# A change to a kernel

A Trainium2 kernel in Tile. Each change is traced through the code before it is run; then its result is given, and at the end why.

## The inputs

From the reference program:

~~~python
D_MODEL = 1024
BATCH = 1
SEQ = 256
DEPTH = 2
CTX_LEN = 256
GRID_W = 64
N_MIXERS = 4
Q_BLOCK = 128
ROPE_THETA = 10000.0
NORM_EPS = 1e-6
N_MOD = 9
D_FF = 2816
NEG_INF = -1e30
DA_QK_DIM = 64
DA_HEADS = D_MODEL // (2 * DA_QK_DIM)
DA_V_DIM = 2 * DA_QK_DIM
DA_QKV = 2 * DA_HEADS * 2 * DA_QK_DIM + DA_HEADS * DA_V_DIM
GA_HEAD_DIM = 128
GA_HEADS = D_MODEL // GA_HEAD_DIM
GA_KV_HEADS = 2
MLA_HEADS = 16
MLA_Q_RANK = 256
MLA_KV_RANK = 128
MLA_NOPE_DIM = 64
MLA_ROPE_DIM = 32
MLA_V_DIM = 64
SWA_HEAD_DIM = 64
SWA_HEADS = D_MODEL // SWA_HEAD_DIM
SWA_KV_HEADS = 2
WINDOW = 128
BAND = Q_BLOCK + 2 * WINDOW
DEPTH_2 = 1
HEAD_DIM = 64
DSA_GROUPS = ((128, 1), (512, 4), (2048, 16))
DSA_HEADS_PER_GROUP = 4
DSA_HEADS = DSA_HEADS_PER_GROUP * len(DSA_GROUPS)
MOBA_HEADS = 8
MOBA_BLOCK = 256
MOBA_TOPK = 3
MOBA_Q_CHUNK = 64
D_FF_2 = ((8 * D_MODEL // 3 + 127) // 128) * 128
DSA_WIDTH = DSA_HEADS * HEAD_DIM
MOBA_WIDTH = MOBA_HEADS * HEAD_DIM
EPS = 1e-6
NEG = -1e30
def setup_inputs(seed=0):
    out = dict(first_inputs(seed))
    for name, value in second_inputs(seed + 1).items():
        if name != "x":
            out[name + "_2"] = value
    return out
def setup_inputs(seed=0):
    import zlib
    import numpy as np
    out = dict(_drawn_inputs(seed))
    spreads = {}
    factors = {'da_subln': 4.321,
     'ga_q_norm': 8.0,
     'ga_k_norm': 8.0,
     'norm_ffn1_2': 8.0,
     'norm_mix_2': 8.0,
     'norm_ffn2_2': 23.447,
     'norm_final_2': 8.123}
    for name, (base, spread) in spreads.items():
        noise = np.random.default_rng([zlib.crc32(name.encode()), seed]).standard_normal(out[name].shape)
        drawn = base * np.exp(spread * noise) if base else spread * noise
        out[name] = __import__('jax').numpy.asarray(drawn.astype(out[name].dtype))
    for name, factor in factors.items():
        out[name] = (out[name] * factor).astype(out[name].dtype)
    return out
~~~

## The kernel

This version passes the check below. Parts that the changes do not touch are left out, as marked.

~~~python
from contextlib import ExitStack
import concourse.bass as bass
import concourse.tile as tile
from concourse import mybir
from concourse._compat import with_exitstack
F32 = mybir.dt.float32
F32R = mybir.dt.float32r
AF = mybir.ActivationFunctionType
ALU = mybir.AluOpType
AX = mybir.AxisListType
P = 128
D = 1024
KB = D // P
S = 256
DFF = 2816
NJ = DFF // P
EPS = 1e-6
GA_SCALE = 128.0 ** -0.5
N_RAW = 5
N_WS = 8
N_SCR = 6
N_ARENA = 34
class Split:
    def __init__(self, pool, tag, name, nblk, width):
        self.width = width
        self.kpu = 1024 // width
        n = -(-nblk // self.kpu)
        self.hi = [pool.tile([P, self.kpu, width], F32R, tag=tag, name=f"{name}_h{i}") for i in range(n)]
        self.lo = [pool.tile([P, self.kpu, width], F32R, tag=tag, name=f"{name}_l{i}") for i in range(n)]
    def at(self, which, k, c0=0, c1=None):
        u = (self.hi if which == 0 else self.lo)[k // self.kpu]
        return u[:, k % self.kpu, c0:(self.width if c1 is None else c1)]
class Rec:
    pass
class Order:
    def __init__(self):
        self.todo = []
    def add(self, due, fn):
        self.todo.append((due, len(self.todo), fn))
    def steps(self, due, steps):
        for dt, fn in steps:
            self.add(due + dt, fn)
    def issue(self):
        for _, _, fn in sorted(self.todo, key=lambda x: x[:2]):
            fn()
class Kern:
    def __init__(self, ctx, tc, a):
# ... lines 48 to 50 left out
        ep = lambda **kw: ctx.enter_context(tc.tile_pool(**kw))
# ... lines 52 to 60 left out
    def nm(self, s):
        self.n += 1
        return f"{s}{self.n}"
    def ps(self):
        return self.psp.tile([P, 512], F32, tag="ps", name=self.nm("ps"))
    def unit(self, shape, dt=F32):
        return self.ar.tile(shape, dt, tag="u", name=self.nm("u"))
    def scr(self, shape):
        return self.scrp.tile(shape, F32, tag="scr", name=self.nm("scr"))
    def small(self, n):
        return self.sm.tile([P, n], F32, tag=f"sm{n}", name=self.nm("sm"))
    def asplit(self, nblk, width):
        return Split(self.ar, "u", self.nm("s"), nblk, width)
    def split(self, hi, lo, src):
        self.nc.scalar.activation(hi, src, AF.Copy)
        self.nc.vector.tensor_tensor(lo, src, hi.bitcast(F32), ALU.subtract)
    def split_scaled(self, hi, lo, src, scale):
        self.nc.scalar.activation(hi, src, AF.Copy, scale=scale)
        self.nc.vector.scalar_tensor_tensor(lo, src, scale, hi.bitcast(F32), ALU.mult, ALU.subtract)
    def mm3(self, out, lhi, llo, rhi, rlo, start, stop):
        mm = self.nc.tensor.matmul
        mm(out, lhi, rhi, start=start, stop=False)
        mm(out, lhi, rlo, start=False, stop=False)
        mm(out, llo, rhi, start=False, stop=stop)
    def wdma(self, src, shape):
        raw = self.rawp.tile(shape, F32, tag="raw", name=self.nm("raw"))
        self.nc.sync.dma_start(raw, src)
        return raw
    def wsplit(self, raw, arena=False):
        shape = raw.shape
        if arena:
            hi, lo = self.unit(shape, F32R), self.unit(shape, F32R)
        else:
            hi = self.wsp.tile(shape, F32R, tag="ws", name=self.nm("wh"))
            lo = self.wsp.tile(shape, F32R, tag="ws", name=self.nm("wl"))
        self.split(hi, lo, raw)
        return hi, lo
    def wload(self, src, shape, arena=False):
        return self.wsplit(self.wdma(src, shape), arena)
    def wdma256(self, w, c0):
        return [
            self.wdma(w[512 * x:512 * x + 512, c0:c0 + 256].rearrange("(k p) c -> p k c", p=P), [P, 4, 256])
            for x in range(2)
        ]
    def wcols(self, w, c0, nk=KB):
        return self.wload(w[:, c0:c0 + P].rearrange("(k p) c -> p k c", p=P), [P, nk, P])
    def wrows(self, w, k, arena=False):
        return self.wload(w[k * P:(k + 1) * P, :], [P, D], arena)
    def wpair(self, w, kp, c0, n=512):
        return self.wload(
            w[kp * 256:(kp + 1) * 256, c0:c0 + n].rearrange("(k p) c -> p k c", p=P), [P, 2, n]
        )
    def setup(self):
        nc, a, cp = self.nc, self.a, self.cp
        self.ident = cp.tile([P, P], F32, name="ident")
        nc.sync.dma_start(self.ident, a["k_ident"])
        self.junk = cp.tile([P, 512], mybir.dt.bfloat16, name="junk")
        self.mhalf = cp.tile([P, 1], F32, name="mhalf")
        nc.vector.memset(self.mhalf, -0.5)
        cc = cp.tile([16, P], F32, name="cc")
        nc.sync.dma_start(cc[0:8, :], a["c"].rearrange("b (k p) -> (b k) p", p=P))
        nc.sync.dma_start(cc[8:16, :], a["c_ctx"].rearrange("(k p) -> k p", p=P))
        pt = self.ps()
        nc.tensor.transpose(pt[:, 0:16], cc, self.ident[0:16, 0:16])
        self.sc = cp.tile([P, KB, 32], F32, name="sc")
        nc.vector.memset(self.sc, 0.0)
        nc.scalar.activation(
            self.sc[:, :, 0:2], pt[:, 0:16].rearrange("p (s k) -> p k s", s=2), AF.Silu
        )
        self.adab = [self.cols(a["ada_b"][0].rearrange("(k p) -> k p", p=P), 72, "adab0")]
        self.ng = self.cols(a["norm_g"].rearrange("l n (k p) -> (l n k) p", p=P), 96, "ng")
        self.mods = [cp.tile([P, 72, 2], F32, name=f"mods{i}") for i in range(2)]
        self.amod = [cp.tile([P, 3, 2, KB], F32, name=f"amod{i}") for i in range(2)]
        self.gmod = [cp.tile([P, 3, 2, KB], F32, name=f"gmod{i}") for i in range(2)]
        self.sel = cp.tile([P, 2, 2], F32, name="sel")
        iv = self.ident.rearrange("p (h q r) -> p h q r", h=2, q=2)
        nc.vector.tensor_tensor(self.sel, iv[:, 0, :, 0:2], iv[:, 1, :, 0:2], ALU.add)
    def setup_late(self):
        nc, a, cp = self.nc, self.a, self.cp
        self.adab.append(self.cols(a["ada_b"][1].rearrange("(k p) -> k p", p=P), 72, "adab1"))
        n2 = cp.tile([24, P], F32, name="n2")
        for i, nme in enumerate(("norm_ffn1_2", "norm_mix_2", "norm_ffn2_2")):
            nc.scalar.dma_start(n2[8 * i:8 * i + 8, :], a[nme].rearrange("b (k p) -> (b k) p", p=P))
        self.n2 = self.cols(None, 24, "n2c", rows=n2)
    def cols(self, src, n, name, rows=None):
        nc = self.nc
        if rows is None:
            rows = self.scr([n, P])
            nc.scalar.dma_start(rows, src)
        pt = self.ps()
        nc.tensor.transpose(pt[:, 0:n], rows, self.ident[0:n, 0:n])
        t = self.cp.tile([P, n], F32, name=name)
        nc.vector.tensor_copy(t, pt[:, 0:n])
        return t
    def ada_group(self, i, gi):
        nc = self.nc
        w = self.a["ada_w"][i]
        ng = 4 if gi < 4 else 2
        pm = self.ps()
        for k in range(KB):
            for h in range(ng // 2):
                raw = self.rawp.tile([P, D], F32, tag="raw", name=self.nm("ada"))
# ... lines 163 to 192 left out
    def fill(self, n=1):
        while n and self.pending:
            if next(self.pending[0], self) is self:
                self.pending.pop(0)
            else:
                n -= 1
    def mod_a(self, i, j):
        for s in range(2):
            m = 3 * j + 1
            self.nc.vector.scalar_tensor_tensor(
                self.amod[i][:, j, s, :], self.mods[i][:, m * 8:m * 8 + 8, s], 1.0,
                self.ng[:, (6 * i + 2 * j) * 8:(6 * i + 2 * j) * 8 + 8], ALU.add, ALU.mult,
            )
    def mod_g(self, i, j):
        for s in range(2):
            m = 3 * j + 2
            self.nc.vector.scalar_tensor_tensor(
                self.gmod[i][:, j, s, :], self.mods[i][:, m * 8:m * 8 + 8, s],
                1.0 if j == 1 else 0.5,
                self.ng[:, (6 * i + 2 * j + 1) * 8:(6 * i + 2 * j + 1) * 8 + 8], ALU.mult, ALU.mult,
            )
    def bcast_rows(self, col):
        nc = self.nc
        g = self.unit([P, D])
        for h in range(2):
            pt = self.ps()
            for b in range(4):
                k = 4 * h + b
                nc.tensor.transpose(
                    pt[:, b * P:(b + 1) * P], col[:, k:k + 1].to_broadcast([P, P]), self.ident
                )
            nc.scalar.activation(g[:, h * 512:(h + 1) * 512], pt, AF.Copy)
        return g
    def half_squares(self, src, ss):
        self.nc.scalar.activation(self.junk, src, AF.Square, scale=1.0 / 32, accum_out=ss)
    def rstd(self, ss):
        nc = self.nc
        v, r = self.small(1), self.small(1)
        nc.vector.scalar_tensor_tensor(v, ss[:, 0:1], EPS, ss[:, 1:2], ALU.add, ALU.add)
        nc.gpsimd.tensor_tensor(r, v, self.mhalf, ALU.pow)
        return r
    def rstd_of(self, ss, n, width):
        nc = self.nc
        v = self.small(width)
        nc.vector.tensor_scalar(v, ss, 1.0 / n, EPS, ALU.mult, ALU.add)
        r = self.small(width)
        nc.gpsimd.tensor_tensor(r, v, self.mhalf[:, 0:1].to_broadcast([P, width]), ALU.pow)
        return r
    def gated(self, h, y, g, half):
        nc = self.nc
        st = Rec()
        st.yg = []
        def products(k):
            if k == 0:
                st.ss = self.small(2)
            t = self.scr([P, 512])
            nc.vector.tensor_tensor(t, y[k], g[:, k * 512:(k + 1) * 512], ALU.mult)
            self.half_squares(y[k], st.ss[:, k:k + 1])
            st.yg.append(t)
        def stat():
            st.r = self.rstd(st.ss)
        def add():
            for k in range(2):
                sl = slice(k * 512, (k + 1) * 512)
                nc.vector.scalar_tensor_tensor(h[:, sl], st.yg[k], st.r, h[:, sl], ALU.mult, ALU.add)
        return [(-half, lambda: products(0)), (0.0, lambda: products(1)), (1.6, stat), (2.6, add)], 3.9, 0.6
    def plain(self, h, y, half, w=0.5):
        def add(k):
            sl = slice(k * 512, (k + 1) * 512)
            self.nc.vector.scalar_tensor_tensor(h[:, sl], y[k], w, h[:, sl], ALU.mult, ALU.add)
        return [(-half, lambda: add(0)), (0.0, lambda: add(1))], 0.8, half
    def begin(self, lT, nk, nt, w, tail):
        c = Rec()
        c.lT, c.nk, c.nt, c.w, c.tail = lT, nk, nt, w, tail
        c.y = [None] * nt
        c.ws = {}
        c.done = set()
        return c
    def load_rows(self, c, ks, arena=False):
        for kk in ks:
            c.ws[kk] = self.wrows(c.w, kk, arena)
    def piece(self, c, t, ks, halves=(0, 1)):
        if c.y[t] is None:
            c.y[t] = [self.ps(), self.ps()]
        for hf in halves:
            sl = slice(hf * 512, (hf + 1) * 512)
            for k in ks:
                hi, lo = c.ws[k]
                self.mm3(c.y[t][hf], c.lT.at(0, k, t * P, (t + 1) * P), c.lT.at(1, k, t * P, (t + 1) * P),
                         hi[:, sl], lo[:, sl], k == 0, k == c.nk - 1)
                c.done.add((t, k))
    def contract(self, c, residual, nxt):
        nk, nt, tail = c.nk, c.nt, c.tail
        for k0 in range(0, nk - tail, 2):
            if k0 not in c.ws:
                self.load_rows(c, (k0, k0 + 1))
            for t in range(nt):
                if (t, k0) not in c.done:
                    self.piece(c, t, (k0, k0 + 1))
        ks = range(nk - tail, nk)
        self.load_rows(c, ks, arena=True)
        o = Order()
        step = 0.216 * 6 * tail
        for t in range(nt):
            for hf in range(2):
                o.add(step * (t + hf / 2), lambda t=t, hf=hf: self.piece(c, t, ks, (hf,)))
        done = []
        for t in range(nt):
            steps, took, half = residual(t, c.y[t], step / 2)
            o.steps(step * (t + 1) + 0.2, steps)
            done.append((step * (t + 1) + 0.2 + took, half))
        nxt.enter(o, done, step * nt)
        o.issue()
    def to_features(self, out_hi, out_lo, src, nb, scale=1.0):
        pt = self.ps().rearrange("p (b t) -> p b t", t=P)
        for b in range(nb):
            self.nc.tensor.transpose(pt[:, b, :], src[:, b * P:(b + 1) * P], self.ident)
        self.split_scaled(out_hi, out_lo, pt[:, 0:nb, :], scale)
    def transposed_probs(self, pT, p, t, nk):
        pt = self.ps().rearrange("p (b t) -> p b t", t=P)
        for b in range(nk):
            self.nc.tensor.transpose(pt[:, b, :], p[:, b * P:(b + 1) * P], self.ident)
        sl = slice(t * P, (t + 1) * P)
        self.split(pT[0][:, 0:nk, sl], pT[1][:, 0:nk, sl], pt[:, 0:nk, :])
    def pipeline(self, items, stages, lags):
        for step in range(len(items) + max(x for x in lags if x is not None)):
            for fn, lag in zip(stages, lags):
                if lag is None:
                    fn(step)
                elif 0 <= step - lag < len(items):
                    fn(items[step - lag])
class Phase:
    T = S
    def __init__(self, k):
        self.k = k
        self.nc = k.nc
        self.a = k.a
        self.nt = self.T // P
    def scale(self, s):
        raise NotImplementedError
    def bias(self, s):
        return None
    def stats(self, t, half=0.0):
        k, h = self.k, self.h[t]
        st = Rec()
        def squares(hf):
            if hf == 0:
                st.ss = k.small(2)
            k.half_squares(h[:, hf * 512:(hf + 1) * 512], st.ss[:, hf:hf + 1])
        def rstd():
            st.r = k.rstd(st.ss)
        def rows():
            self.xn[t] = k.unit([P, D])
            for hf in range(2):
                sl = slice(hf * 512, (hf + 1) * 512)
                self.nc.vector.tensor_scalar(self.xn[t][:, sl], h[:, sl], st.r, None, ALU.mult)
        return [(-half, lambda: squares(0)), (0.0, lambda: squares(1)), (1.0, rstd), (1.8, rows)], 2.8
    def turn(self, tiles, blocks):
        nc, k = self.nc, self.k
        w = P * len(tiles)
        s = tiles[0] // 2
        pt = k.ps()[:, 0:len(blocks) * w].rearrange("p (b t) -> p b t", t=w)
        for q, b in enumerate(blocks):
            for x, t in enumerate(tiles):
                nc.tensor.transpose(pt[:, q, x * P:(x + 1) * P], self.xn[t][:, b * P:(b + 1) * P], k.ident)
        A, B = self.scale(s), self.bias(s)
        c0 = tiles[0] * P
        for q, b in enumerate(blocks):
            hi, lo = self.xT.at(0, b, c0, c0 + w), self.xT.at(1, b, c0, c0 + w)
            if B is None:
                k.split_scaled(hi, lo, pt[:, q, :], A[:, b:b + 1])
            else:
                f = k.scr([P, w])
                nc.scalar.activation(f, pt[:, q, :], AF.Identity, scale=A[:, b:b + 1], bias=B[:, b:b + 1])
                nc.vector.tensor_copy(hi, f)
                nc.vector.tensor_tensor(lo, f, hi.bitcast(F32), ALU.subtract)
    def enter(self, o, done, t_end):
        self.xT = self.k.asplit(KB, self.T)
        self.xn = [None] * self.nt
        ready = []
        for t in range(self.nt):
            steps, took = self.stats(t, done[t][1])
            o.steps(done[t][0], steps)
            ready.append(done[t][0] + took)
        self.ready = ready
        if self.T == 512:
            for s in range(2):
                for kk in range(4):
                    o.add(ready[2 * s + 1] + 0.9 * kk,
                          lambda s=s, kk=kk: self.turn((2 * s, 2 * s + 1), (2 * kk, 2 * kk + 1)))
        else:
            for t in range(2):
                for kk in range(2):
                    o.add(ready[t] + 0.9 * kk, lambda t=t, kk=kk: self.turn((t,), range(4 * kk, 4 * kk + 4)))
        self.lead(o, t_end)
    def lead(self, o, t_end):
        pass
    def columns(self, p, w, t0, t1):
        hi, lo = w
        for b in range(KB):
            self.k.mm3(p[:, t0:t1], hi[:, b, :], lo[:, b, :],
                       self.xT.at(0, b, t0, t1), self.xT.at(1, b, t0, t1), b == 0, b == KB - 1)
    def tokens(self, pp, w, kp, tiles, n=512):
        hi, lo = w
        for t in tiles:
            for q in range(2):
                b = 2 * kp + q
                self.k.mm3(pp[t][:, 0:n], self.xT.at(0, b, t * P, (t + 1) * P), self.xT.at(1, b, t * P, (t + 1) * P),
                           hi[:, q, :], lo[:, q, :], b == 0, b == KB - 1)
class Modulated(Phase):
    def __init__(self, k, i, j):
        self.i, self.j = i, j
        super().__init__(k)
    def scale(self, s):
        return self.k.amod[self.i][:, self.j, s, :]
    def bias(self, s):
        m = 3 * self.j
        return self.k.mods[self.i][:, m * 8:m * 8 + 8, s]
    def gates(self):
        self.g = [self.k.bcast_rows(self.k.gmod[self.i][:, self.j, s, :]) for s in range(self.nout // 2)]
    def residual(self, t, y, half):
        return self.k.gated(self.h[t], y, self.g[t // 2], half)
class Ffn:
    def next_pair(self, q, jp):
        k = self.k
        w, c0 = (self.wg, self.wu)[q]
        self.w[q] = [k.wsplit(x) for x in k.wdma256(w, c0 + jp * 256)]
        self.p[q] = [k.ps(), k.ps()]
    def lead(self, o, t_end):
        if self.T == S:
            return self.lead_tokens(o, t_end)
        k = self.k
        self.begun = S
        self.w = [None, None]
        self.p = [[None, None] for _ in range(2)]
        def dma(q):
            if q == 0:
                self.raw = [None, None]
            w, c0 = (self.wg, self.wu)[q]
            self.raw[q] = k.wdma256(w, c0)
        def split(q):
            self.w[q] = [k.wsplit(x) for x in self.raw[q]]
            self.p[q] = [k.ps(), k.ps()]
        for q in range(2):
            o.add(t_end - 10 + q, lambda q=q: dma(q))
            o.add(t_end - 5 + 4 * q, lambda q=q: split(q))
            for c in range(2):
                o.add(t_end + 5.2 * q + 2.6 * c, lambda q=q, c=c: self.half(q, c, 0, S))
    def lead_tokens(self, o, t_end):
        k = self.k
        self.w, self.p = [None, None], [[None, None] for _ in range(2)]
        self.tw, raw, self.tok = {}, {}, {}
        parts = [(0, 0), (0, 1), (1, 0)]
        def dma(jp, q):
            w, c0 = (self.wg, self.wu)[q]
            raw[jp, q] = k.wdma256(w, c0 + jp * 256)
        def split(jp, q):
            self.tw[jp, q] = [k.wsplit(x, arena=jp > 0) for x in raw[jp, q]]
        for n, (jp, q) in enumerate(parts):
            o.add(t_end - 15 + 2.6 * n, lambda jp=jp, q=q: dma(jp, q))
            o.add(t_end - 14 + 2.6 * n, lambda jp=jp, q=q: split(jp, q))
            for t in range(2):
                at = (max(t_end, self.ready[0] + 1.9), self.ready[1] + 1.9)[t]
                o.add(at + 2.6 * n, lambda jp=jp, q=q, t=t: self.token_half(jp, q, t))
    def token_half(self, jp, q, t):
        if q == 0:
            self.tok[jp, t] = self.k.ps()
        p = self.tok[jp, t][:, 256 * q:256 * q + 256]
        for b in range(KB):
            hi, lo = self.tw[jp, q][b // 4]
            self.k.mm3(p, self.xT.at(0, b, t * P, (t + 1) * P), self.xT.at(1, b, t * P, (t + 1) * P),
                       hi[:, b % 4, :], lo[:, b % 4, :], b == 0, b == KB - 1)
    def token_post(self, jp, t):
        k, nc = self.k, self.nc
        p = self.tok[jp, t]
        sg, hf = k.scr([P, 256]), k.scr([P, 256])
        nc.scalar.activation(sg, p[:, 0:256], AF.Silu)
        nc.vector.tensor_tensor(hf, sg, p[:, 256:512], ALU.mult)
        def turn():
            u, b0, sl = 2 * jp // 4, 2 * jp % 4, slice(t * P, (t + 1) * P)
            k.to_features(self.hT.hi[u][:, b0:b0 + 2, sl], self.hT.lo[u][:, b0:b0 + 2, sl], hf, 2)
        return turn
    def half(self, q, c, t0, t1):
        p = self.p[q][c]
        for b in range(KB):
            hi, lo = self.w[q][b // 4]
            cc = slice(c * P, (c + 1) * P)
            self.k.mm3(p[:, t0:t1], hi[:, b % 4, cc], lo[:, b % 4, cc],
                       self.xT.at(0, b, t0, t1), self.xT.at(1, b, t0, t1), b == 0, b == KB - 1)
    def post(self, j, pg, pu):
        k, T = self.k, self.T
        sg = k.scr([P, T])
        self.nc.scalar.activation(sg, pg[:, 0:T], AF.Silu)
        hf = k.scr([P, T])
        self.nc.vector.tensor_tensor(hf, sg, pu[:, 0:T], ALU.mult)
        k.split(self.hT.at(0, j), self.hT.at(1, j), hf)
    def body(self, nxt):
        k, T = self.k, self.T
        self.hT = k.asplit(NJ, T)
        first = 0
        late = []
        if T == S:
            first = 2
            self.begun = 0
            (w, c0) = self.wu
            self.tw[1, 1] = [k.wsplit(x) for x in k.wdma256(w, c0 + 256)]
            self.next_pair(0, first)
            for t in range(2):
                late.append(self.token_post(0, t))
            self.token_half(1, 1, 0)
            late.pop(0)()
            self.token_half(1, 1, 1)
            late.pop(0)()
            self.next_pair(1, first)
            for t in range(2):
                late.append(self.token_post(1, t))
        for jp in range(first, NJ // 2):
            t0 = self.begun if jp == 0 else 0
            for q in range(2):
                p = self.p[q]
                for c in range(2):
                    if t0 < T:
                        self.half(q, c, t0, T)
                    if jp:
                        k.fill(self.fills)
                    if late:
                        late.pop(0)()
                    if q:
# ... lines 521 to 525 left out
        if self.gates:
            self.gates()
        k.contract(k.begin(self.hT, NJ, self.nt, self.wd, 4 if self.nt == 4 else 6), self.residual, nxt)
class ModFfn(Ffn, Modulated):
    fills = 0
    def __init__(self, k, i, j, T):
        self.T = T
        super().__init__(k, i, j)
        self.nout = self.nt
        w = self.a["ffn_w_in"][i, j // 2]
        self.wg, self.wu, self.wd = (w, 0), (w, DFF), self.a["ffn_w_out"][i, j // 2]
class FirstFfn(ModFfn):
    fills = 1
    def start(self):
# ... lines 540 to 546 left out
        for t in range(4):
            nc.sync.dma_start(self.h[t], (a["x"] if t < 2 else a["ctx"])[0, (t % 2) * P:(t % 2 + 1) * P, :])
        mod = []
        w = [None, None]
        def dma_mod(b):
            mod.append([
                k.wdma(a["ada_w"][0, :, q * D + b * P:q * D + (b + 1) * P].rearrange("(k p) c -> p k c", p=P),
                       [P, KB, P]) for q in range(2)])
        def dma_w(x):
            w[x] = [k.wdma(src[512 * x:512 * x + 512, c0:c0 + 256].rearrange("(k p) c -> p k c", p=P), [P, 4, 256])
                    for src, c0 in (self.wg, self.wu)]
        def split_w(x):
            for q in range(2):
                self.w[q][x] = k.wsplit(w[x][q])
        def mod_products(b):
            pm = k.ps()
            for kk in range(KB):
                for q in range(2):
                    g = 32 * (2 * (kk % 2) + q)
                    nc.tensor.matmul(pm[g:g + 32, 0:P], k.sc[:, kk, :], mod[b][q][:, kk, :],
                                     start=kk < 2, stop=kk >= KB - 2)
            ms = k.scr([P, P])
            nc.scalar.activation(ms, pm[:, 0:P], AF.Copy)
            return pm, ms
        def mod_columns(b, pm, ms):
            pc = pm[:, 256:260].rearrange("p (q s) -> p q s", q=2)
            nc.tensor.matmul(pc, ms, k.sel, start=True, stop=True)
            mv = k.mods[0].rearrange("p (m k) s -> p m k s", k=KB)[:, 0:2, b, :]
            bv = k.adab[0].rearrange("p (m k) -> p m k", k=KB)[:, 0:2, b:b + 1]
            nc.vector.tensor_tensor(mv, pc, bv.to_broadcast([P, 2, 2]), ALU.add)
            nc.vector.scalar_tensor_tensor(k.amod[0][:, 0, :, b], k.mods[0][:, KB + b, :], 1.0,
                                           k.ng[:, b:b + 1].to_broadcast([P, 2]), ALU.add, ALU.mult)
        def turn_in(b):
            pt = k.ps()
            for t in range(4):
                nc.tensor.transpose(pt[:, t * P:(t + 1) * P], self.xn[t][:, b * P:(b + 1) * P], k.ident)
            return pt
        def modulate(b, pt):
            f = k.scr([P, self.T])
            for s in range(2):
                sl = slice(s * S, (s + 1) * S)
                nc.scalar.activation(f[:, sl], pt[:, sl], AF.Identity,
                                     scale=self.scale(s)[:, b:b + 1], bias=self.bias(s)[:, b:b + 1])
            hi, lo = self.xT.at(0, b), self.xT.at(1, b)
            nc.vector.tensor_copy(hi, f)
            nc.vector.tensor_tensor(lo, f, hi.bitcast(F32), ALU.subtract)
        def products(b, q):
            for c in range(2):
                hi, lo = self.w[q][b // 4]
                cc = slice(c * P, (c + 1) * P)
                k.mm3(self.p[q][c], hi[:, b % 4, cc], lo[:, b % 4, cc], self.xT.at(0, b), self.xT.at(1, b),
                      b == 0, b == KB - 1)
        dma_mod(0)
        dma_w(0)
        for b in range(1, 4):
            dma_mod(b)
        o = Order()
        for t in range(4):
            steps, took = self.stats(t)
            o.steps(1.46 * t, steps)
        o.issue()
        pt = None
        for b in range(KB + 1):
            if b < KB:
                pm, ms = mod_products(b)
                nt = turn_in(b)
            if b == 0:
                split_w(0)
            if b:
                products(b - 1, 0)
            if b < KB:
                mod_columns(b, pm, ms)
                modulate(b, nt)
            if b == 2:
                dma_w(1)
            if b == 4:
                split_w(1)
            if 2 <= b < 6:
                dma_mod(b + 2)
            if b:
                products(b - 1, 1)
class PlainFfn(Ffn, Phase):
    fills = 0
    def __init__(self, k, n, wg, wu, wd):
        super().__init__(k)
        self.n = n
        self.wg, self.wu, self.wd = (wg, 0), (wu, 0), wd
    def scale(self, s):
        return self.k.n2[:, 8 * self.n:8 * self.n + 8]
    gates = None
    def residual(self, t, y, half):
        return self.k.plain(self.h[t], y, half)
class DiffAttention(Modulated):
    T = 512
    nout = 4
    def block(self, part, h, r):
        r.part, r.h = part, h
        r.w = self.k.wcols(self.w, part * 1024 + h * P)
        r.p = self.k.ps()
    def lead(self, o, t_end):
        self.w = self.a["da_w_in"][0]
        self.setup(o, t_end)
        self.started = []
        for n, (h, part) in enumerate(((0, 0), (0, 1), (1, 0), (1, 1))):
            r = Rec()
            self.started.append(r)
            o.add(t_end - 8 + 2.6 * n, lambda r=r, h=h, part=part: self.block(part, h, r))
            o.add(t_end + 2.6 * n, lambda r=r: self.columns(r.p, r.w, 0, S))
    def setup(self, o, t_end):
        nc, k, a = self.nc, self.k, self.a
        def consts():
            lam = k.scr([P, 256])
            nc.sync.dma_start(lam, a["da_lambda"].rearrange("b f d -> b (f d)").to_broadcast([P, 256]))
            pr = k.scr([P, 2, 64])
            lv = lam.rearrange("p (a b d) -> p a b d", a=2, b=2)
            nc.vector.tensor_tensor(pr, lv[:, :, 0, :], lv[:, :, 1, :], ALU.mult)
            ls, le = k.small(2), k.small(2)
            nc.vector.tensor_reduce(ls, pr, AX.X, ALU.add)
            nc.scalar.activation(le, ls, AF.Exp)
            self.nlam = k.cp.tile([P, 1], F32, name="nlam")
            nc.vector.tensor_tensor(self.nlam, le[:, 1:2], le[:, 0:1], ALU.subtract)
            lam_init = 0.8 - 0.6
            nc.vector.tensor_scalar(self.nlam, self.nlam, -lam_init, None, ALU.add)
            self.sub = k.cp.tile([P, 1], F32, name="subln")
            nc.sync.dma_start(self.sub, a["da_subln"].rearrange("b d -> d b"))
            nc.vector.tensor_scalar(self.sub, self.sub, 1.0 - lam_init, None, ALU.mult)
            self.onesc = k.cp.tile([P, 1], F32, name="onesc")
            nc.vector.memset(self.onesc, 1.0)
            self.rt = k.unit([P, 3, S])
            nc.sync.dma_start(self.rt, a["k_rope64"])
        self.consts = consts
    def rope_in(self, r):
        nc, k = self.nc, self.k
        r.dst = k.unit([P, 2, 512], F32R)
        r.x = k.scr([P, S])
        nc.scalar.activation(r.x, r.p[:, 0:S], AF.Copy)
        sc = 0.125 if r.part == 0 else 1.0
        k.split_scaled(r.dst[:, 0, S:512], r.dst[:, 1, S:512], r.p[:, S:512], sc)
    def rope_out(self, r):
        nc, k = self.nc, self.k
        nc.tensor.matmul(r.p[:, 0:S], self.rt[:, 2, 0:P], r.x, start=True, stop=True)
        f = k.scr([P, S])
        nc.vector.tensor_tensor(f, r.p[:, 0:S], self.rt[:, 1, :], ALU.mult)
        nc.vector.tensor_tensor(r.x, r.x, self.rt[:, 0, :], ALU.mult)
        nc.vector.tensor_tensor(f, f, r.x, ALU.add)
        sc = 0.125 if r.part == 0 else 1.0
        k.split_scaled(r.dst[:, 0, 0:S], r.dst[:, 1, 0:S], f, sc)
    def body(self, nxt):
        nc, k, a = self.nc, self.k, self.a
        h = self.h
        hd = k.dp.tile([4, P, D], F32, name="h_spill")
        for t in range(4):
            nc.sync.dma_start(hd[t], h[t])
        self.consts()
        blocks = [[None, None] for _ in range(8)]
        for r in self.started:
            self.columns(r.p, r.w, S, 512)
            self.rope_in(r)
            blocks[r.h][r.part] = r
        v = [[k.unit([P, 2, 512], F32R) for _ in range(4)] for _ in range(2)]
        for half in range(2):
            pp = [k.ps() for _ in range(4)]
            for kp in range(4):
                self.tokens(pp, k.wpair(self.w, kp, 2048 + half * 512), kp, range(4))
                if half == 0:
                    self.rope_out(self.started[kp])
            for t in range(4):
                k.split(v[0][2 * half + t // 2][:, t % 2, :], v[1][2 * half + t // 2][:, t % 2, :], pp[t])
        self.oT = k.asplit(8, 512)
        todo = []
        late = []
        for hh in range(2, 8):
            for part in range(2):
                r = Rec()
                blocks[hh][part] = r
                def first(r=r, hh=hh, part=part):
                    self.block(part, hh, r)
                    self.columns(r.p, r.w, 0, S)
                def second(r=r):
                    self.columns(r.p, r.w, S, 512)
                    self.rope_in(r)
                    late.append(lambda: self.rope_out(r))
                todo += [first, second]
        items = []
        for hh in range(8):
            for s in range(2):
                g = Rec()
                g.h, g.s = hh, s
                g.k0, g.nk = (0, 4) if s == 0 else (2, 2)
                for tt in range(2):
                    it = Rec()
                    it.g, it.tt = g, tt
                    items.append(it)
        def scores(it):
# ... lines 741 to 744 left out
            w = g.nk * P
            q, kk = [blocks[g.h][x].dst for x in range(2)]
            e = k.unit([P, 2, 512])
            nm, den, r = k.small(2), k.small(2), k.small(2)
            for sb in range(2):
                pr = slice(64 * sb, 64 * sb + 64)
                sc = k.ps()
                tq, tk = slice(t * P, (t + 1) * P), slice(g.k0 * P, 512)
                k.mm3(sc[:, 0:w], q[pr, 0, tq], q[pr, 1, tq], kk[pr, 0, tk], kk[pr, 1, tk], True, True)
                nc.vector.tensor_reduce(nm[:, sb:sb + 1], sc[:, 0:w], AX.X, ALU.max, negate=True)
                nc.scalar.activation(e[:, sb, 0:w], sc[:, 0:w], AF.Exp,
                                     bias=nm[:, sb:sb + 1], accum_out=den[:, sb:sb + 1])
# ... lines 757 to 762 left out
        def turn(it):
            g = it.g
            if it.tt == 0:
                g.pT = [k.unit([P, 4, S], F32R) for _ in range(2)]
            k.transposed_probs(g.pT, it.pm, it.tt, g.nk)
        def values(it):
            g = it.g
            if it.tt == 0:
                return
            g.po = k.ps()
            c = (g.h % 4) * P
            for b in range(g.nk):
                kb = g.k0 + b
                vh, vl = [x[2 * (g.h // 4) + kb // 2][:, kb % 2, c:c + P] for x in v]
                k.mm3(g.po[:, 0:S], vh, vl, g.pT[0][:, b, :], g.pT[1][:, b, :], b == 0, b == g.nk - 1)
            g.sq = k.scr([P, S])
            nc.scalar.activation(g.sq, g.po[:, 0:S], AF.Square)
# ... lines 780 to 782 left out
                return
            for tt in range(2):
                nc.tensor.matmul(g.po[:, S + tt:S + tt + 1], g.sq[:, tt * P:(tt + 1) * P], self.onesc,
                                 start=True, stop=True)
            v1 = k.small(2)
            nc.vector.tensor_tensor(v1, g.po[:, S:S + 2], g.r0, ALU.mult)
            nc.vector.tensor_tensor(v1, v1, g.r0, ALU.mult)
            rs = k.rstd_of(v1, P, 2)
            g.rs = k.small(2)
            nc.vector.tensor_tensor(g.rs, rs, g.r0, ALU.mult)
        def outs(it):
            g = it.g
            if it.tt == 0:
                return
            of = k.scr([P, S])
            nc.scalar.activation(of, g.po[:, 0:S], AF.Copy, scale=self.sub)
            for tt in range(2):
                nc.tensor.transpose(g.po[:, S + tt * P:S + (tt + 1) * P],
                                    g.rs[:, tt:tt + 1].to_broadcast([P, P]), k.ident)
            nc.vector.tensor_tensor(of, of, g.po[:, S:2 * S], ALU.mult)
            c = slice(g.s * S, (g.s + 1) * S)
            k.split(self.oT.at(0, g.h)[:, c], self.oT.at(1, g.h)[:, c], of)
        def between(step):
            if late:
                late.pop(0)()
            if todo:
                todo.pop(0)()
            k.fill(1 if step % 8 else 2)
            for fn in ahead.get(step, ()):
                fn()
        c = k.begin(self.oT, 8, 4, a["da_w_out"][0], 4)
        ahead = {
            24: [lambda: k.load_rows(c, (0, 1))],
            26: [lambda: k.load_rows(c, (2, 3))],
            28: [lambda: k.piece(c, 3, (0, 1))],
            30: [lambda: k.piece(c, 3, (2, 3))],
            32: [self.gates, lambda: k.piece(c, 2, (0, 1))],
            33: [lambda: k.piece(c, 2, (2, 3))],
            34: [lambda: k.piece(c, 1, (0, 1))],
            35: [lambda: k.piece(c, 1, (2, 3))],
        }
        k.pipeline(items, (scores, between, turn, values, square_sums, outs), (0, None, 1, 2, 3, 4))
        k.fill(99)
        for t in range(4):
            h[t] = k.unit([P, D])
            nc.sync.dma_start(h[t], hd[t])
        nxt.h = h
        k.contract(c, self.residual, nxt)
class GroupedAttention(Modulated):
    T = 512
    nout = 2
    def lead(self, o, t_end):
        k = self.k
        self.w = self.a["ga_w_in"][0]
        self.pq = [[None] * 2 for _ in range(2)]
        self.rope_tables(o, t_end)
        def piece(kp):
            if kp == 0:
                self.pq[0] = [k.ps() for _ in range(2)]
            self.tokens(self.pq[0], self.wq[kp], kp, range(2))
        self.wq = [None] * 4
        for kp in range(4):
            def load(kp=kp):
                self.wq[kp] = k.wpair(self.w, kp, 0)
            o.add(t_end - 8 + 2.6 * kp, load)
            o.add(t_end + 2.6 * kp, lambda kp=kp: piece(kp))
    def rope_tables(self, o, t_end):
        nc, k, a = self.nc, self.k, self.a
        def load():
            self.rt = k.unit([P, 2, 2, P])
            nc.sync.dma_start(self.rt, a["k_rope128"])
            self.gn = k.unit([P, 2, P])
            nc.sync.dma_start(self.gn[:, 0, :], a["ga_q_norm"].to_broadcast([P, P]))
            nc.sync.dma_start(self.gn[:, 1, :], a["ga_k_norm"].to_broadcast([P, P]))
        def fold():
            rt, gn = self.rt, self.gn
            self.tabs = tabs = k.unit([P, 2, 2, 2, P])
            sw = lambda x: x.rearrange("p (e two) -> p e two", two=2)
            for qk in range(2):
                for t in range(2):
                    nc.vector.tensor_tensor(tabs[:, qk, t, 0, :], rt[:, t, 0, :], gn[:, qk, :], ALU.mult)
                    for par in range(2):
                        nc.vector.tensor_tensor(
                            sw(tabs[:, qk, t, 1, :])[:, :, par], sw(rt[:, t, 1, :])[:, :, par],
                            sw(gn[:, qk, :])[:, :, 1 - par], ALU.mult)
        self.fold = fold
        o.add(t_end - 8, load)
    def rope(self, dst, src, tabs, nh):
        nc, k = self.nc, self.k
        cs, sn = tabs
        t1, t2 = k.scr([P, nh * P]), k.scr([P, nh * P])
        v = lambda x: x.rearrange("p (h d) -> p h d", d=P)
        nc.vector.tensor_tensor(v(t1), v(src), cs[:, None, :].to_broadcast([P, nh, P]), ALU.mult)
        sw = lambda x: x.rearrange("p (h e two) -> p h e two", two=2, e=P // 2)
        s4 = sn.rearrange("p (e two) -> p e two", two=2)
        for par in range(2):
            nc.vector.tensor_tensor(
                sw(t2)[:, :, :, par], sw(src)[:, :, :, 1 - par],
                s4[:, None, :, par].to_broadcast([P, nh, P // 2]), ALU.mult,
            )
        nc.vector.tensor_tensor(dst, t1, t2, ALU.add)
    def heads(self, p, t, qk, nh):
        nc, k = self.nc, self.k
        ss = k.small(4)
        for x in range(nh):
            nc.scalar.activation(k.junk[:, 0:P], p[:, x * P:(x + 1) * P], AF.Square, accum_out=ss[:, x:x + 1])
        r = k.rstd_of(ss[:, 0:nh], P, nh)
        xn = k.scr([P, nh * P])
        for x in range(nh):
            nc.scalar.activation(xn[:, x * P:(x + 1) * P], p[:, x * P:(x + 1) * P], AF.Copy, scale=r[:, x:x + 1])
        tok = k.scr([P, nh * P])
        if t < 2:
            self.rope(tok, xn, (self.tabs[:, qk, t, 0, :], self.tabs[:, qk, t, 1, :]), nh)
        else:
            nc.vector.tensor_tensor(tok.rearrange("p (h d) -> p h d", d=P), xn.rearrange("p (h d) -> p h d", d=P),
                                    self.gn[:, 1:2, :].to_broadcast([P, nh, P]), ALU.mult)
        return tok
    def body(self, nxt):
        nc, k, a = self.nc, self.k, self.a
        qT = k.asplit(8, S)
        kT = k.asplit(2, 512)
        v = [k.unit([P, 4, S], F32R) for _ in range(2)]
        def q_heads(c, t):
            tok = self.heads(self.pq[c][t], t, 0, 4)
            sl = slice(t * P, (t + 1) * P)
            return lambda: k.to_features(qT.hi[c][:, :, sl], qT.lo[c][:, :, sl], tok, 4, GA_SCALE)
        def k_heads(pp, t):
            tok = self.heads(pp[t], t, 1, 2)
            sl = slice(t * P, (t + 1) * P)
            return lambda: k.to_features(kT.hi[0][:, :, sl], kT.lo[0][:, :, sl], tok, 2)
        self.fold()
        pk = [k.ps() for _ in range(4)]
        todo = []
        for kp in range(4):
            self.tokens(pk, k.wpair(self.w, kp, 1024), kp, range(4))
            if kp < 2:
                todo.append(q_heads(0, kp))
            else:
                todo.pop(0)()
        self.pq[1] = [k.ps() for _ in range(2)]
        for kp in range(4):
            t = kp
            self.tokens(self.pq[1], k.wpair(self.w, kp, 512), kp, range(2))
            k.split(v[0][:, t, :], v[1][:, t, :], pk[t][:, 256:512])
            todo.append(k_heads(pk, t))
            if kp >= 1:
                todo.pop(0)()
        todo.pop(0)()
# ... lines 931 to 940 left out
        def scores(it):
            g, t = it.g, it.t
            sc = k.ps()
            k.mm3(sc, qT.at(0, g.x, t * P, (t + 1) * P), qT.at(1, g.x, t * P, (t + 1) * P),
                  kT.at(0, g.kv), kT.at(1, g.kv), True, True)
            nm, den, r = k.small(1), k.small(1), k.small(1)
            nc.vector.tensor_reduce(nm, sc, AX.X, ALU.max, negate=True)
            it.e = k.unit([P, 512])
            nc.scalar.activation(it.e, sc, AF.Exp, bias=nm, accum_out=den)
            nc.vector.reciprocal(r, den)
            if t == 0:
                nc.scalar.activation(it.e, it.e, AF.Copy, scale=r)
            else:
                nc.vector.tensor_scalar(it.e, it.e, r, None, ALU.mult)
        def between(step):
            if more and step >= 1:
                more.pop(0)()
        def turn(it):
            g = it.g
            if it.t == 0:
                g.pT = [k.unit([P, 4, S], F32R) for _ in range(2)]
            k.transposed_probs(g.pT, it.e, it.t, 4)
        def values(it):
            g = it.g
            if it.t == 0:
                return
            po = k.ps()
            for b in range(4):
                k.mm3(po[:, 0:S], v[0][:, b, g.kv * P:(g.kv + 1) * P], v[1][:, b, g.kv * P:(g.kv + 1) * P],
                      g.pT[0][:, b, :], g.pT[1][:, b, :], b == 0, b == 3)
            k.split(oT.at(0, g.x), oT.at(1, g.x), po[:, 0:S])
        k.pipeline(items, (scores, between, turn, values), (0, None, 2, 4))
        self.h = nxt.h = self.h[0:2]
        self.gates()
        k.contract(k.begin(oT, 8, 2, a["ga_w_out"][0], 6), self.residual, nxt)
class HybridMixer(Phase):
    def scale(self, s):
        return self.k.n2[:, 8:16]
    def residual(self, t, y, half):
        return self.k.plain(self.h[t], y, half, 0.5)
    def project(self, c0):
        p = self.k.ps()
        self.columns(p, self.k.wcols(self.w, c0), 0, S)
        return p[:, 0:S]
    def lead(self, o, t_end):
        self.w = self.a["w_in_2"][0]
        self.first = []
        def load():
            self.pats = [self.k.unit([P, 2, 2, S]) for _ in range(2)]
            for x in range(2):
                self.nc.sync.dma_start(self.pats[x], self.a["k_pats"][:, 2 * x:2 * x + 2])
            self.first.append(self.k.wcols(self.w, 2304))
        o.add(t_end - 6, load)
    def attend(self, jobs, every):
        nc, k = self.nc, self.k
        items = []
        for oT, ob, heads in jobs:
            j = Rec()
            j.dst = (oT.at(0, ob), oT.at(1, ob))
            for hi, grp in enumerate(heads):
                hd = Rec()
# ... lines 1002 to 1006 left out
        def scores(it):
# ... lines 1008 to 1010 left out
            for g, (qT, kT, pb, base, pat, slope, v) in enumerate(grp):
                pr = slice(base, base + 64)
                sc = k.ps()
                k.mm3(sc[:, 0:wd], qT.at(0, pb, t * P, (t + 1) * P)[pr, :], qT.at(1, pb, t * P, (t + 1) * P)[pr, :],
                      kT.at(0, pb, 0, wd)[pr, :], kT.at(1, pb, 0, wd)[pr, :], True, True)
                nc.vector.scalar_tensor_tensor(e[:, g, 0:wd], self.pats[pat // 2][:, pat % 2, t, 0:wd], slope,
                                               sc[:, 0:wd], ALU.mult, ALU.add)
            nm, den, r = k.small(1), k.small(1), k.small(1)
            ev = e[:, :, 0:wd]
            nc.vector.tensor_reduce(nm, ev, AX.XY, ALU.max, negate=True)
            nc.scalar.activation(ev, ev, AF.Exp, bias=nm, accum_out=den)
            nc.vector.reciprocal(r, den)
            nc.vector.tensor_scalar(ev, ev, r, None, ALU.mult)
        def turn(it):
            hd, t = it.hd, it.t
            nk = t + 1
            if t == 0:
                hd.pT = [k.unit([P, 2, 2, S], F32R) for _ in hd.grp]
            for g in range(len(hd.grp)):
                pt = k.ps().rearrange("p (b t) -> p b t", t=P)
                for b in range(nk):
                    nc.tensor.transpose(pt[:, b, :], it.e[:, g, b * P:(b + 1) * P], k.ident)
                sl = slice(t * P, (t + 1) * P)
                k.split(hd.pT[g][:, 0, 0:nk, sl], hd.pT[g][:, 1, 0:nk, sl], pt[:, 0:nk, :])
# ... lines 1035 to 1050 left out
    def body(self, nxt):
        nc, k, a, h = self.nc, self.k, self.a, self.h
        w = self.w
        hd = k.dp.tile([2, P, D], F32, name="h_spill2")
# ... lines 1055 to 1062 left out
        def values(c0, n, dst, head0):
            pp = [k.ps(), k.ps()]
            for kp in range(4):
                self.tokens(pp, k.wpair(w, kp, c0, n), kp, range(2), n)
            for t in range(2):
                for x in range(n // 256):
# ... lines 1069 to 1075 left out
        def vt(dst, n):
            return [[z[n // 4][:, (n % 4) * 2 + b, :] for b in range(2)] for z in dst]
        def qk(dst, x, c0, scale, w0=None):
            if w0:
                p = k.ps()
                self.columns(p, w0, 0, S)
                p = p[:, 0:S]
            else:
                p = self.project(c0 + x * P)
            k.split_scaled(dst.at(0, x), dst.at(1, x), p, scale)
        for x in range(4):
            qk(qb, x, 2304, 0.125, self.first[0] if x == 0 else None)
            qk(kb, x, 2816, 1.0)
        values(3328, 512, vb, 0)
        todo = []
        def every(n=1):
            for _ in range(n):
                if todo:
                    todo.pop(0)()
# ... lines 1095 to 1106 left out
        def up(wsrc, nk, y, x):
            hi, lo = k.wcols(wsrc, x * P, nk)
            p = k.ps()
            for b in range(nk):
                k.mm3(p[:, 0:S], hi[:, b, :], lo[:, b, :], y.at(0, b), y.at(1, b), b == 0, b == nk - 1)
            return p[:, 0:S]
        def gate(c0, x, dst):
            nc.scalar.activation(dst, self.project(c0 + x * P), AF.Tanh, scale=0.5)
        def gated_b(x):
            th = k.scr([P, S])
            gate(4864, x, th)
            nc.vector.scalar_tensor_tensor(fb[x // 4][:, x % 4, :], th, 1.0, up(a["w_up_b_2"][0], 4, yb, x),
                                           ALU.add, ALU.mult)
# ... lines 1120 to 1125 left out
        for x in range(2):
# ... lines 1127 to 1133 left out
            jobs.append((ya, x, heads))
        self.attend(jobs, lambda step: every(2 if step < 3 else 1))
        every(99)
        mT = k.asplit(8, S)
        for x in range(8):
# ... lines 1139 to 1141 left out
            nc.vector.tensor_tensor(f, f, fb[x // 4][:, x % 4, :], ALU.add)
            k.split(mT.at(0, x), mT.at(1, x), f)
        for t in range(2):
            h[t] = k.unit([P, D])
# ... lines 1146 to 1148 left out
class Final(Phase):
    def enter(self, o, done, t_end):
        nc, k, a = self.nc, self.k, self.a
        def load():
            self.g = k.unit([P, D])
            nc.sync.dma_start(self.g, a["norm_final_2"].rearrange("(b d) -> b d", b=1).to_broadcast([P, D]))
        o.add(t_end - 8, load)
        for t in range(2):
            st = Rec()
            def squares(hf, t=t, st=st):
                if hf == 0:
                    st.ss = k.small(2)
                k.half_squares(self.h[t][:, hf * 512:(hf + 1) * 512], st.ss[:, hf:hf + 1])
            def store(t=t, st=st):
                r = k.rstd(st.ss)
                x = k.unit([P, D])
                for hf in range(2):
                    sl = slice(hf * 512, (hf + 1) * 512)
                    nc.vector.scalar_tensor_tensor(x[:, sl], self.h[t][:, sl], r, self.g[:, sl], ALU.mult, ALU.mult)
                    nc.sync.dma_start(a["out"][0, t * P:(t + 1) * P, sl], x[:, sl])
            end, half = done[t]
            o.steps(end, [(-half, lambda sq=squares: sq(0)), (0.0, lambda sq=squares: sq(1)), (0.8, store)])
    def body(self, nxt):
        pass
def run(k):
# ... lines 1174 to 1187 left out
    for n, ph in enumerate(phases):
# ... lines 1189 to 1191 left out
        if n == 2:
            k.pending.append(k.ada_group(1, 4))
            ph.fills = 1
        ph.body(phases[n + 1] if n + 1 < len(phases) else None)
@with_exitstack
def tile_hybrid_stack(ctx: ExitStack, tc: tile.TileContext, a: dict):
    run(Kern(ctx, tc, a))
def constants():
    import numpy as np
    f4 = np.float32
    def rope(rot, by_features=False):
        rows = S // 64
        row = np.repeat(np.arange(rows), 64).astype(f4)
        col = np.tile(np.arange(64), rows).astype(f4)
# ... lines 1206 to 1211 left out
        if by_features:
            swap = np.zeros((P, S), f4)
            swap[np.arange(P), np.arange(P) ^ 1] = 1.0
            return np.ascontiguousarray(
                np.stack([np.tile(cs.T, (2, 1)), np.tile(sn.T, (2, 1)), swap], axis=1))
# ... lines 1217 to 1230 left out
_INS = [
# ... lines 1232 to 1238 left out
def kernel(**inputs):
# ... lines 1240 to 1245 left out
    data = {name: _np.ascontiguousarray(inputs[name]) for name in _INS}
    data.update(constants())
    arrays, aps = {}, {}
    for name, arr in data.items():
        arrays[f"in_{name}_dram"] = arr
        aps[name] = nc.dram_tensor(
            f"in_{name}_dram", arr.shape, _mybir.dt.from_np(arr.dtype), kind="ExternalInput"
        ).ap()
    aps["out"] = nc.dram_tensor("out_0_dram", (1, S, D), _mybir.dt.float32, kind="ExternalOutput").ap()
# ... lines 1255 to 1259 left out
~~~

## The check

Each version is built for the chip and then run in the instruction-level simulator with its race detector on. The run must end, and the outputs must be finite and agree with the reference within bounds. A version can fail by a data race, a semaphore race, a deadlock, NaN or inf, wrong values, a read of memory that it has not written, or a refusal by the build. The simulator fills memory that was never written with NaN and refuses most reads of bytes that still belong to an earlier tile. Tile gives a tile its slot at its first write; tiles of one tag take their slots in the order in which the code first writes them, while other ready work may be reordered; a deadlock over slots is found when the kernel is built.

## Change 1, to the kernel above

~~~diff
--- before.py
+++ after.py
@@ -378,7 +378,7 @@
         if self.T == 512:
             for s in range(2):
                 for kk in range(4):
-                    o.add(ready[2 * s + 1] + 0.9 * kk,
+                    o.add(ready[2 * s + 1] + 1.4 * (1 - s) + 0.9 * kk,
                           lambda s=s, kk=kk: self.turn((2 * s, 2 * s + 1), (2 * kk, 2 * kk + 1)))
         else:
             for t in range(2):
~~~

### Trace

1. The diff has one hunk, in `Phase.enter`, branch `self.T == 512`. The due time of `self.turn((2*s, 2*s+1), (2*kk, 2*kk+1))` gains `1.4 * (1 - s)`: +1.4 for s=0, +0 for s=1. No shape, tag or index changes. It touches the issue order of the s=0 turns, which take a `ps` tile, read `xn[0]` and `xn[1]`, take `scr` tiles (when a bias exists) and write `xT` columns 0..255.

2. How the due times act. `Order.issue` runs `sorted(self.todo, key=lambda x: x[:2])`, so the numbers decide program order. Tile derives dependencies from that order: a read placed before a write gets no read-after-write edge to it. The numbers are therefore more than a priority hint.

3. The numbers for the first `contract`, FirstFfn into the phase whose `enter` it calls. `body` passes tail 4 for `self.nt == 4`, so step = 0.216 * 6 * 4 = 5.184. `nxt.enter(o, done, step * nt)` gives t_end = 20.736. `gated` returns took 3.9 and half 0.6, so done[t] = 5.184(t+1) + 4.1. `stats` returns 2.8, so ready[t] = 5.184(t+1) + 6.9:
   - ready[0] 12.084
   - ready[1] 17.268
   - ready[2] 22.452
   - ready[3] 27.636

4. The turns for s=0. Before: 17.268, 18.168, 19.068, 19.968, all below 20.736. After: 18.668, 19.568, 20.468, 21.368. The last, kk=3, now lies past t_end by 0.632. The turns for s=1 stay at 27.636 to 30.336.

5. Are the inputs of the moved turns still ready? The `rows` step of `stats` for t=1 is due at done[1] + 1.8 = 14.468 + 1.8 = 16.268 and writes `xn[1]`. All four turns come later than that, so the delay harms nothing on the producer side.

6. Who reads `xT` columns 0..255, and when? In `DiffAttention.lead`, `o.add(t_end + 2.6 * n, lambda r=r: self.columns(r.p, r.w, 0, S))` has n=0 due at 20.736. `columns` loops `for b in range(KB)` and calls `mm3` with `self.xT.at(0, b, t0, t1)` and `self.xT.at(1, b, t0, t1)`. Trips b=0..5 read blocks turned at 18.668, 19.568 and 20.468, already issued. Trips b=6 and b=7 read blocks that only the kk=3 turn writes, and that turn is due at 21.368. The sort puts the read first.

7. Might something else have written those bytes under that name? `asplit(KB, 512)` builds a `Split` with kpu = 1024 // 512 = 2, so blocks 6 and 7 form `hi[3]` and `lo[3]`, fresh `F32R` tiles of tag `u` made in this `enter`. Their only writers are `turn` with blocks (6, 7): kk=3 for s=0 at 21.368 and for s=1 at 30.336. At 20.736 neither tile has a first write, hence not even a slot by the stated rule. The arena slots are reused, so the bytes are either another tile's or never written. No printed line closes this.

8. Does the next consumer matter? n=1 is due at 23.336, after 21.368, so it is in order. Only the n=0 columns are early; they accumulate b=6 and b=7 into `started[0].p`, the query projection of head 0.

9. The attention phase's own `contract` uses `k.begin(self.oT, 8, 4, a["da_w_out"][0], 4)`: step 5.184 and `gated` again. A following Ffn with T=512 adds `self.half(q, c, 0, S)` at `t_end + 5.2 * q + 2.6 * c`, due 20.736 for q=0, c=0, and `half` also loops all eight b. The same fault recurs at any such transition.

10. GroupedAttention. `piece(kp)` is due at t_end + 2.6 kp and `tokens` reads only b = 2kp and 2kp+1; kp=3 is due at 28.536, after 21.368. This one holds. T=256 phases take the unchanged branch.

11. PSUM and scratch order. Block n=3 allocates at t_end - 8 + 7.8 = 20.536, but its `r.p` is first written by its columns at 28.536. The n=0 columns now write their bank before turn kk=3 writes its own. The pool's depth is in left-out `__init__` lines; this possible slot effect is secondary to the certain missing write.

12. Weighing: the n=0 `columns` read of `hi[3]` and `lo[3]` precedes every write of them in program order, on every schedule, at the first 512-wide transition. No dependency can make the later turn feed it. Wrong values or NaN could only follow from that read. The expected first failure is a read of a tile that holds nothing of its own yet; a builder complaint or a slot cycle over the same read is the lesser alternative.

Verdict before the run: it reads memory that it has not written, or goes out of bounds (chance of passing: 2 in 100).

### Result

The version read memory that it had not written, or went out of bounds.

~~~text
RuntimeError: Attempt to read data for sbuf tensor s447_h3_2862 (id: 415) accessed memory that's potentially conflicting with
  - s94_h5_598 (line 28, id: 103)
~~~

## Trying a fix

Steps 6 and 7 found it: `s447_h3` is the fourth hi unit, blocks 6 and 7, read at 20.736 before its turn at 21.368; `s94_h5`, a unit of an earlier, longer split, still owns the bytes. Step 9's `half` needs the same later due time.

~~~diff
--- before.py
+++ after.py
@@ -438,5 +438,6 @@
             o.add(t_end - 5 + 4 * q, lambda q=q: split(q))
             for c in range(2):
-                o.add(t_end + 5.2 * q + 2.6 * c, lambda q=q, c=c: self.half(q, c, 0, S))
+                o.add(max(t_end + 5.2 * q + 2.6 * c, self.ready[1] + 5.0),
+                      lambda q=q, c=c: self.half(q, c, 0, S))
     def lead_tokens(self, o, t_end):
         k = self.k
@@ -652,5 +653,5 @@
             self.started.append(r)
             o.add(t_end - 8 + 2.6 * n, lambda r=r, h=h, part=part: self.block(part, h, r))
-            o.add(t_end + 2.6 * n, lambda r=r: self.columns(r.p, r.w, 0, S))
+            o.add(max(t_end + 2.6 * n, self.ready[1] + 5.0), lambda r=r: self.columns(r.p, r.w, 0, S))
     def setup(self, o, t_end):
         nc, k, a = self.nc, self.k, self.a
~~~

The first reader moves to 17.268 + 5.0 = 22.268, after the last s=0 turn at 21.368 and before the next reader at 23.336. The turns keep their delay. Tile and bank counts stay the same; only the first write of one accumulator moves behind that turn's. The `scr` overlap with `gated`, two held products and two turn tiles, fits in 6. A slot cycle through left-out lines is the remaining, small risk. Chance of passing: 92 in 100.

The patched version passed the check.

The run confirms that issuing the first `columns` and the first `half` after the last s=0 `turn` cures the fault, with the 1.4 kept; it was not run on a chip. Neither hunk was tested alone. The first reader gives up 1.532 of early due time, where anything over 0.632 would do. The 5.0 is a literal: the last s=0 turn is due at `ready[1]` + 4.1, so a turn delay in `Phase.enter` longer by more than 0.9 would need it raised.

## Why change 1 failed

The deciding rule, from the check's text, is that a tile gets its slot at its first write and most reads of bytes that still belong to an earlier tile are refused; `Order.issue` alone decides which comes first. Before the change a margin of 20.736 - 19.968 = 0.768 protected these lines. A chip would be harmed too: with no earlier write to depend on, the matmuls would take foreign bytes as blocks 6 and 7 (not run).

The trace in hindsight. The forecast before the first run was right. Steps 4, 6 and 7 decided it, and they hold. The result settles step 7's doubt about the bytes of `hi[3]`: the simulator reports them as conflicting with another tile's, not merely as unwritten. `mm3` reads the hi block before the lo block, so the run stopped before it read `lo[3]`.

Step 9's second site, `half` at `t_end + 5.2 * q + 2.6 * c`, has the same arithmetic, but the phase order is left out and the failing run stopped at one read, so that site was not shown to fail; the patched version moves it as well. Step 11 rested on the left-out `__init__`; the patched version, which issues the read after the turn, says nothing of the early order's slots. Step 10 holds: `piece(3)` at 28.536 follows 21.368, and the patched version leaves `piece` alone.

To carry over. When a change delays a producer in a list sorted by due time, compare, for each width and phase, each consumer's due time with that of the last producer of the bytes it reads; if the consumer comes first, it reads bytes that lack that write. A consumer may still come before producers of other blocks, as `piece(0)` does in step 10.
